# A change to a kernel

A Trainium2 kernel in raw Bass. Each change is traced through the code before it is run; then its result is given, and at the end why.

## The inputs

From the reference program:

~~~python
D_MODEL = 1024
BATCH = 1
SEQ = 256
DEPTH = 1
DEC_BATCH = 8
DEC_SEQ = 1
PAST_LEN = 256
PAGE_SIZE = 128
H_A = 4
DK_A = 128
DV_A = 128
W_A = H_A * DV_A
HGRN_CHUNK = 64
H_B = 4
DK_B = 64
DV_B = 2 * DK_B
QK_B = H_B * 2 * DK_B
W_B = H_B * DV_B
Q_BLOCK = 128
NEG_INF = -1e30
N_EXPERTS = 32
TOP_K = 4
D_FF = D_MODEL
SWIGLU_LIMIT = 7.0
SWIGLU_ALPHA = 1.702
MOE_BLOCK = 128
EPS = 1e-6
IN_SPLITS = (W_A, 2 * W_A, 3 * W_A, 4 * W_A, 4 * W_A + QK_B, 4 * W_A + 2 * QK_B,
             4 * W_A + 2 * QK_B + W_B, 4 * W_A + 2 * QK_B + W_B + D_MODEL)
D_IN = 4 * W_A + 2 * QK_B + W_B + 2 * D_MODEL
kernel_name = 'hgrn2_diffattn_moe_decoder_step'
~~~

The reference program's inputs, by name, type and shape:

~~~text
x_prompt: float32 [1, 256, 1024]
x_sample: float32 [8, 1, 1024]
cache_k: float32 [1, 20, 128, 4, 128]
cache_v: float32 [1, 20, 128, 4, 128]
state_hgrn: float32 [1, 8, 4, 128, 128]
page_table: int32 [8, 2]
c_prompt: float32 [1, 1024]
c_sample: float32 [8, 1024]
w_mod: float32 [1, 1024, 6144]
b_mod: float32 [1, 6144]
g_pre_mix: float32 [1, 1024]
g_post_mix: float32 [1, 1024]
g_pre_ffn: float32 [1, 1024]
g_post_ffn: float32 [1, 1024]
w_in: float32 [1, 1024, 5632]
hgrn_lb: float32 [2, 512]
g_hgrn: float32 [1, 4, 128]
lam_q1: float32 [1, 64]
lam_k1: float32 [1, 64]
lam_q2: float32 [1, 64]
lam_k2: float32 [1, 64]
g_subln: float32 [1, 128]
w_proj_a: float32 [1, 512, 1024]
w_proj_b: float32 [1, 512, 1024]
w_out: float32 [1, 1024, 1024]
w_router: float32 [1, 1024, 32]
b_router: float32 [1, 32]
w_gate_up: float32 [1, 32, 1024, 2048]
b_gate_up: float32 [1, 32, 2048]
w_down: float32 [1, 32, 1024, 1024]
b_down: float32 [1, 32, 1024]
~~~

## The kernel

This version passes the check below. Parts that the changes do not touch are left out, as marked.

~~~python
import math
from contextlib import ExitStack
import numpy as np
import concourse.bass as bass
from concourse import mybir
F32 = mybir.dt.float32
BF16 = mybir.dt.bfloat16
I32 = mybir.dt.int32
U32 = mybir.dt.uint32
ALU = mybir.AluOpType
ACT = mybir.ActivationFunctionType
AX = mybir.AxisListType.X
P = 128
D = 1024
KC = D // P
TP = 256
NS = 8
T = TP + NS
NCH = 3
# ... lines 20 to 22 left out
CHUNK = 64
NHC = TP // CHUNK
# ... lines 25 to 27 left out
E = 32
TOPK = 4
M = 32
MAXB = E + T * TOPK // M + 1
# ... lines 32 to 100 left out
AUX_ORDER = ["vt"] + [f"xt{k}" for k in range(KC)] + ["mt0"] + """
# ... lines 102 to 106 left out
CHUNKS = [2, 0, 1]
AUX = {n: i for i, n in enumerate(AUX_ORDER)}
# ... lines 109 to 111 left out
def build(nc, a, o):
    ctx = ExitStack()
    with ctx:
# ... lines 115 to 117 left out
        def S(name):
            if name not in sems:
                sems[name] = ctx.enter_context(nc.semaphore(name))
            return sems[name]
        big = sb("big", [P, (NSLOT - 1) * UNIT])
# ... lines 123 to 151 left out
        biases = sb("biases", [96, 2 * D], BF16)
        sel = sb("sel", [96, E], BF16)
        zeros = sb("zeros", [96, P], BF16)
# ... lines 155 to 159 left out
        tab = sb("tab", [1, E + 1], I32)
# ... lines 161 to 165 left out
        PB = [ctx.enter_context(nc.psum_tensor(f"PB{i}", [P, 512], F32)) for i in range(8)]
        def C(name, rows=P):
            at, w = CONST[name]
            return cst[0:rows, at:at + w]
        ident = C("ident")
# ... lines 171 to 174 left out
        AQ, FG, LN, GC, KK, KD, ET, OA, OB = (
# ... lines 176 to 196 left out
        xn = wide[:, :].rearrange("p (c d) -> p c d", c=NCH)
# ... lines 198 to 239 left out
        def sv(n, lo=0, hi=None, rows=P, r0=0):
            s, w = sm[n]
            return small[r0:rows, s + lo:s + (w if hi is None else hi)]
        mo = {}
# ... lines 244 to 257 left out
        mask = cst[:, dead + 896:dead + 992].rearrange("p (c e) -> p c e", c=NCH)
# ... lines 259 to 263 left out
        mo["Pg"] = cst[:, dead + 512:dead + 608]
        square = modf[:, 0:D]
        ysq = modf[:, 0:512]
        ffn_scale = [(0, D, gates[:, 0:D])]
        ffn_shift = [(0, 512, tok[:, :]), (512, D, gpost[:, :])]
        ffn_scale_s = [(0, 768, attf[0:NS, :]), (768, D, C("sbias", NS)[:, 0:256])]
        ffn_shift_s = [(0, 512, modf[0:NS, 1024:1536]), (512, D, gpre[0:NS, :])]
        x1r = big[:, 3 * UNIT:3 * UNIT + NCH * D].rearrange("p (c d) -> p c d", c=NCH)
        g2r = big[:, 4 * UNIT:4 * UNIT + 2 * D].rearrange("p (s d) -> p s d", s=2)
        outr = big[:, 5 * UNIT:5 * UNIT + NCH * D].rearrange("p (c d) -> p c d", c=NCH)
        acc_of = {(0, 0): PB[0], (0, 1): PB[1], (1, 0): PB[2], (1, 1): PB[3]}
        GU = PB[4]
        DN, MISC, ACC2 = (PB[5 + ((AUX["pos"] + 1) + i) % 3] for i in range(3))
        def acc(c, half):
            return acc_of[c, half][:, :]
# ... lines 279 to 286 left out
        def aux(name):
            return PB[5 + (AUX[name] + 1) % 3]
        rows_of = [P, P, NS]
# ... lines 290 to 303 left out
        def _(sp):
            wmod = a["w_mod"][0].rearrange("(k p) n -> p k n", p=P)
            win = a["w_in"][0].rearrange("(k p) n -> p k n", p=P)
            def load_pa():
                w = a["w_proj_a"][0].rearrange("(h p) n -> p h n", p=P)
                sp.wait_ge(S("self_ready"), 1)
                sp.wait_ge(S("pd_ready"), H)
                sp.dma_start(pa_tile[0], w[:, :, 0:512]).then_inc(S("pa0_landed"), 16)
                sp.wait_ge(S("ms_ready"), 1)
                sp.dma_start(pa_tile[1], w[:, :, 512:1024]).then_inc(S("pa1_landed"), 16)
            for dst, src in ((vrows[VC:VC + 8, :], a["c_prompt"].rearrange("a (k p) -> (a k) p", p=P)),
                             (vrows[VC + 8:VC + 72, :], a["c_sample"].rearrange("a (k p) -> (a k) p", p=P)),
                             (ident, a["consts"][:, 0:P])):
                sp.dma_start(dst, src).then_inc(S("small_loaded"), 16)
            sp.dma_start(x[:, 0:2, :], a["x_prompt"][0].rearrange("(c p) d -> p c d", p=P)).then_inc(S("x_loaded"), 16)
            for n, u in enumerate(UNITS):
                if n >= 4:
                    sem, value = after_unit(n - 4)
                    sp.wait_ge(S(sem), value)
# ... lines 323 to 337 left out
                sp.dma_start(dst, src).then_inc(S(f"piece{n % 4}_landed"), 16)
            def load_unit(n):
# ... lines 340 to 344 left out
                sp.dma_start(unit_slot(n), src).then_inc(unit_landed(n)[0], 16)
            sp.wait_ge(S("merge_full"), 2 * KC)
            sp.wait_ge(S("st_stored"), 16)
            for h in range(2):
                sp.wait_ge(S(f"s0_{h}_stored"), 32)
            for n in range(4):
                load_unit(n)
            sp.wait_ge(S("merge_free"), 2 * KC)
            load_unit(7)
            sp.wait_ge(S("out_stored"), 32)
            load_unit(8)
            sp.wait_ge(S("yo_full"), 4)
            for n in (4, 5):
                load_unit(n)
            sp.wait_ge(S("x_spilled"), 48)
            sp.wait_ge(S("h2_ready"), NCH)
            sp.wait_ge(S("aux_full"), AUX["xb1"] + 1)
            load_unit(6)
            sp.wait_ge(S("aux_full"), AUX["rt1"] + 1)
            load_unit(9)
            sp.wait_ge(S("tab_ready"), 1)
            for n in range(NSLOT, NLOAD):
                e, u = (n - NSLOT) // NU, (n - NSLOT) % NU
                if n == NSLOT or u == 0:
                    before = sp.value_load(used_tab[0:1, e:e + 1], min_val=0, max_val=NU * MAXB)
                sp.wait_ge(S("w_used"), before + (u + 1))
                load_unit(n)
            before = sp.value_load(used_tab[0:1, E - 2:E - 1], min_val=0, max_val=NU * MAXB)
            sp.wait_ge(S("w_used"), before + NU)
            sp.dma_start(x1r[:, 0:2, :], x_spill[0:TP, :].rearrange("(c p) d -> p c d", p=P)).then_inc(S("x1_back"), 16)
            sp.dma_start(g2r[:, 0, :], bass.AP(g_rows.tensor, 9 * D, [[0, P], [1, D]])).then_inc(S("g2_loaded"), 16)
            for j in range(4):
                cols = slice(j * 256, (j + 1) * 256)
                sp.dma_start(x1r[32 * j:32 * j + NS, 2, 0:256], x_spill[TP:T, cols]).then_inc(S("x1_back"), 16)
                sp.dma_start(g2r[32 * j:32 * j + NS, 1, 0:256], g_rows[1, 1:9, cols]).then_inc(S("g2_loaded"), 16)
            for j in range(2):
                sp.wait_ge(S("final_ready"), 2)
                sp.dma_start(o[1][:, 0, j * 256:(j + 1) * 256], outr[32 * j:32 * j + NS, 2, 0:256]
                             ).then_inc(S("samples_stored"), 16)
            sp.wait_ge(S("samples_stored"), 64)
        @block.gpsimd
        def _(pool):
# ... lines 387 to 445 left out
            for which, (g, first) in enumerate(((1, 0), (2, 2), (1, 2), (2, 0))):
                for i in range(2):
                    j = first + i
# ... lines 449 to 455 left out
            pool.memset(xn[:, 2, :], 0.0).then_inc(S("zeroed"), 1)
            for which, parts in ((3, ffn_scale_s), (2, ffn_shift_s)):
                for lo, hi, dst in parts:
                    pool.dma_start(dst, g_rows[which, 1:9, lo:hi]).then_inc(S("ffn_loaded"), 16)
            for lo, hi, dst in ffn_shift:
                pool.dma_start(dst, bass.AP(g_rows.tensor, 2 * 9 * D + lo, [[0, P], [1, hi - lo]])
                               ).then_inc(S("ffn_loaded"), 16)
            pool.wait_ge(S("merge_free"), 2 * KC)
# ... lines 464 to 480 stand in the diff
                    pool.dma_start(b_down[half][32 * j:32 * j + 32, :], a["b_down"][0, :, half * 512:(half + 1) * 512]
                                   ).then_inc(S("bdown_loaded"), 16)
            pool.wait_ge(S("x1_back"), 80)
            pool.wait_ge(S("scaled"), 1)
            pool.tensor_tensor(outr[:, 0, :], outr[:, 0, :], x1r[:, 0, :], ALU.add).then_inc(S("first_ready"), 1)
        @block.tensor
        def _(pe):
            def begin(name):
                if AUX[name] >= 3:
                    pe.wait_ge(S("aux_free"), AUX[name] - 2)
                return aux(name)
            def full(mm):
                mm.then_inc(S("aux_full"), 1)
# ... lines 494 to 497 left out
            def tr(out, in_, n=P):
                return pe.transpose(out, in_, ident[0:n, 0:n])
            pe.wait_ge(S("small_loaded"), 16 * 8)
            full(tr(begin("vt")[:, 0:NV], vrows[0:NV, :], NV))
# ... lines 502 to 513 left out
            def mods_after(u, half):
                for _ in range(MODS_AFTER[2 * IN_ORDER.index(u) + half]):
                    mod_part(*mods.pop(0))
            def mod_cols(name, g):
# ... lines 518 to 521 left out
                full(mm)
# ... lines 523 to 542 left out
            def in_tok(u, *between):
                names = IN_NAMES[u]
                banks = [proj_bank(n) for n in names]
                for half in range(2):
                    w = unit("in", u, half)
                    for c in range(2):
                        for k in range(KC):
                            mm = pe.matmul(banks[c][:, half * 256:(half + 1) * 256], hT[:, k, c * P:(c + 1) * P],
                                           w[:, k * 256:(k + 1) * 256], start=(k == 0), stop=(k == KC - 1))
                        if half:
                            mm.then_inc(S("proj_full"), 1)
                        for step in between[3 * half + c]:
                            step[0](*step[1:])
                    for k in range(KC):
                        j = k % 4
                        mm = pe.matmul(banks[2][32 * j:32 * j + 32, half * 256:(half + 1) * 256], hT[:, k, T - 32:T],
                                       w[:, k * 256:(k + 1) * 256], start=(k < 4), stop=(k >= 4))
                    mm.then_inc(S("proj_full" if half else "tok_half"), 1)
                    mods_after(u, half)
                    for step in between[3 * half + 2]:
                        step[0](*step[1:])
            def x_T(k):
                bank = begin(f"xt{k}")
                pe.wait_ge(S("xn_ready"), 1)
                for c in range(NCH):
                    n = rows_of[c]
                    mm = tr(bank[:, c * P:c * P + n], xn[0:n, c, k * P:(k + 1) * P], n)
                full(mm)
# ... lines 571 to 621 left out
            def value_rows(name):
                bank = begin(name)
                pe.wait_ge(S("cst_loaded"), 16)
# ... lines 625 to 637 left out
            def outer(h):
                banks = [begin(f"ou{h}{b}") for b in range(2)]
                pe.wait_ge(S("aux_free"), AUX["kks"] + 1)
# ... lines 641 to 667 left out
            def out_b(h):
                bank = begin(f"ob{h}")
                pe.wait_ge(S("aux_free"), AUX[f"pt{h}"] + 1)
# ... lines 671 to 675 left out
            def sample_scores():
                bank = begin("ss")
                pe.wait_ge(S("cst_loaded"), 16)
# ... lines 679 to 699 left out
            def sample_outputs():
                bank = begin("sv")
                pe.wait_ge(S("vals_ready"), 1)
                for h in range(H):
                    mm = pe.matmul(bank[:, h * NS:(h + 1) * NS], vals[:, h * P:(h + 1) * P],
                                   C("onehot_e")[:, h:E:H], start=True, stop=True)
                full(mm)
            def state_outputs():
                bank = begin("so")
                pe.wait_ge(S("vals_ready"), 2)
                for h in range(H):
                    mm = pe.matmul(bank[:, h * NS:(h + 1) * NS], vals[:, h * P:(h + 1) * P],
                                   C("onehot_e")[:, 0:NS], start=True, stop=True)
                full(mm)
            def head_sums(branch, sq):
                for i in range(3):
                    bank = begin(f"n{branch}{i}")
                    pe.wait_ge(S(f"sq{branch}_ready"), 1)
                    full(pe.matmul(bank[:, 0:352], C("ones"), sq[:, i * 352:(i + 1) * 352], start=True, stop=True))
            def logit_consts():
                bank = begin("lc")
                pe.wait_ge(S("wr_loaded"), 32)
                pe.wait_ge(S("aux_free"), AUX["mt1"] + 1)
# ... lines 723 to 727 left out
                full(mm)
# ... lines 729 to 755 left out
            def branch(name, src, first):
                for s in range(KC):
                    if first + s == 2:
# ... lines 759 to 764 left out
                    i = first + s
# ... lines 766 to 791 left out
            def x1_T(c, first, *names):
                n = rows_of[c]
                for i, name in enumerate(names):
                    bank = begin(name)
                    pe.wait_ge(S("x1_half"), first + (2 if c == 2 else i + 1))
                    for q in range(KC // len(names)):
# ... lines 798 to 807 stand in the diff
                        pe.wait_ge(S("x1T0_copied"), k // 4 + 1)
                    else:
                        pe.wait_ge(S("x1T1_ready" if k < 4 else "x1T1_copied"), 1)
                    mm = pe.matmul(bank[0:n, 0:E], hT[:, k, c * P:c * P + n], (wr if c == 2 else wrA)[:, k, :],
                                   start=(k == 0), stop=(k == KC - 1))
                full(mm)
            out_rows(0, 0).then_inc(S("yo_full"), 1)
            pe.wait_ge(S("yt_ready"), 2)
            for i in range(2):
                full(pe.matmul(begin(f"ys{i}")[0:NS, :], samples_of, ytile[:, i * 512:(i + 1) * 512],
                               start=True, stop=True))
            out_rows(0, 1).then_inc(S("yo_full"), 1)
            x1_T(2, 0, "xs")
            out_rows(1, 0).then_inc(S("yo_full"), 1)
            x1_T(0, 2, "xa0", "xa1")
# ... lines 823 to 842 stand in the diff
                for c in range(2):
                    for half in range(2):
                        for j in range(4):
                            rows = slice(32 * j, 32 * j + 32)
                            pe.matmul(acc(c, half)[rows, :], gate_T[rows, c * E:(c + 1) * E], b_down[half][rows, :],
# ... lines 848 to 854 left out
            def gather():
                for c in range(NCH):
                    for j in range(4):
                        by_row = xn[:, c, :].rearrange("t (u g i r) -> t g u r i", u=4, g=4, r=2)[:, j]
                        mm = pe.matmul(MISC[32 * j:32 * j + 32, 0:256], mo["Pm"][:, c * M:(c + 1) * M],
                                       by_row, start=(c == 0), stop=(c == NCH - 1))
                mm.then_inc(S("gathered"), 1)
            def scatter_prompt(last, chunks=(0, 1)):
                for c in chunks:
                    for half in range(2):
                        mm = pe.matmul(acc(c, half), mo["PgT"][64 * half:64 * half + 64, c * P:(c + 1) * P],
                                       mo["y"][64 * half:64 * half + 64, :], start=False, stop=last,
                                       tile_position=(64 * half, 0))
                return mm
            def scatter_samples(last):
                for j in range(4):
                    rows = slice(64 * (j // 2), 64 * (j // 2) + 64)
                    mm = pe.matmul(ACC2[32 * j:32 * j + NS, 0:256], mo["PgT"][rows, TP:T],
                                   mo["y"][rows, (j % 2) * 256:(j % 2 + 1) * 256], start=False, stop=last,
                                   tile_position=(64 * (j // 2), 32 * j))
                mm.then_inc(S("scattered"), 1)
            def gates_T():
                for c in range(NCH):
                    n = rows_of[c]
                    for j in range(4):
# ... lines 880 to 896 stand in the diff
                first = pe.value_load(tab[0:1, e:e + 1], min_val=0, max_val=MAXB)
                last = pe.value_load(tab[0:1, e + 1:e + 2], min_val=1, max_val=MAXB)
                with pe.Fori(first, last) as b:
                    pe.wait_ge(S("xT_ready"), b + 1)
                    pe.wait_ge(S("pgT_ready"), b + 1)
                    for j in range(4):
                        pe.matmul(GU[32 * j:32 * j + 32, :], sel[:, e:e + 1].to_broadcast([96, M]), groups(biases[:, :])[:, j // 2, j % 2],
                                  start=True, stop=False)
                    for u in range(4):
                        pe.wait_ge(*unit_landed(e * NU + u))
                        w = unit_slot(e * NU + u)
                        for r in range(2):
                            for j in range(4):
                                mm = pe.matmul(GU[32 * j:32 * j + 32, :], mo["xT"][:, (2 * u + r) * M:(2 * u + r + 1) * M],
# ... lines 911 to 923 left out
                    for u in range(2):
                        pe.wait_ge(*unit_landed(e * NU + 4 + u))
                        w = unit_slot(e * NU + 4 + u)
                        for r in range(4):
                            for half in range(2):
                                j = 2 * half + r % 2
                                mm = pe.matmul(DN[32 * j:32 * j + 32, :], mo["actT"][:, (4 * u + r) * M:(4 * u + r + 1) * M],
                                               w[:, r * D + half * 512:r * D + (half + 1) * 512],
                                               start=(u == 0 and r < 2), stop=(u == 1 and r >= 2))
                        mm.then_inc(S("w_used"), 1)
            nblocks = pe.value_load(tab[0:1, E:E + 1], min_val=1, max_val=MAXB)
            pe.wait_ge(S("y_ready"), nblocks + 1)
            pe.wait_ge(S("pgT_ready"), nblocks + 1)
# ... lines 937 to 940 left out
            for j in range(4):
                mm = pe.matmul(GU[32 * j:32 * j + 32, 0:1], C("onehot_e"), sv("y2", 4, 5), start=True, stop=True)
            mm.then_inc(S("samples_summed"), 1)
        @block.scalar
        def _(act):
            chain = {}
            def do(ins, sem="act_link"):
                chain[sem] = chain.get(sem, 0) + 1
                ins.then_inc(S(sem), 1)
                act.wait_ge(S(sem), chain[sem])
# ... lines 951 to 961 left out
            for c in range(NCH):
                n = rows_of[c]
                do(act.activation(hTf[0:n, 0:D], x[0:n, c, :], ACT.Square,
                                  accum_out=sv("ssq", c, c + 1, n)))
            do(act.activation(sv("rs"), sv("ssq"), ACT.Sqrt, scale=1.0 / D, bias=eps[:, :]), "rms_ready")
            act.wait_ge(S("vt_ready"), 2)
            do(act.activation(sv("lb", 4, 12), sv("lb", 4, 12), ACT.Exp), "lbe_ready")
            for k in range(KC):
                act.wait_ge(S("aux_full"), AUX[f"xt{k}"] + 1)
                act.wait_ge(S("aux_free"), AUX[f"xt{k}"])
                do(act.activation(hT[:, k, :], aux(f"xt{k}")[:, 0:T], ACT.Copy))
                act.nop().then_inc(S("aux_free"), 1)
# ... lines 974 to 977 left out
            def take(dst, name, j, func=ACT.Copy, **kw):
# ... lines 979 to 986 left out
            def take_rows(name, dst):
                for c in range(2):
                    do(act.activation(dst[:, c, :], bank(f"{name}{c}")[:, :], ACT.Copy), "proj_free")
                if name == "va":
                    act.wait_ge(S("aux_full"), AUX["vbT"] + 1)
                do(act.activation(tok[:, :], bank(f"{name}s")[:, :], ACT.Copy), "proj_free")
            for j in range(H):
                take(QT, "bq", j, scale=0.125)
                if j == 0:
                    act.dma_start(cst[:, P:], a["consts"][:, P:]).then_inc(S("cst_loaded"), 16)
# ... lines 997 to 1027 left out
            do(act.activation(KDf, GCf, ACT.Exp, scale=-1.0), "eg_ready")
# ... lines 1029 to 1038 left out
            act.wait_ge(S("aux_free"), AUX["ob3"] + 1)
            for j in range(KC):
                take(gaT, "ga", j, ACT.Sigmoid)
            for j in range(KC):
# ... lines 1043 to 1045 left out
                if j == 5:
                    act.wait_ge(S("ms_ready"), 1)
                    do(act.activation(GCf, GCf, ACT.Ln, bias=eps[:, :]))
                    do(act.activation(GCf, GCf, ACT.Exp, scale=-0.5), "hrms_ready")
# ... lines 1050 to 1052 left out
            act.wait_ge(S("aux_free"), AUX["na0"])
            for i in range(3):
                act.wait_ge(S("aux_full"), AUX[f"na{i}"] + 1)
                do(act.activation(LNf[:, i * 352:(i + 1) * 352], aux(f"na{i}")[:, 0:352], ACT.Ln, scale=1.0 / DV,
                                  bias=eps[:, :]))
                act.nop().then_inc(S("aux_free"), 1)
            do(act.activation(LNf, LNf, ACT.Exp, scale=-0.5), "hrms_ready")
            def y_square(c, i):
                n = rows_of[c]
                if c == 2:
                    act.wait_ge(S("aux_full"), AUX[f"ys{i}"] + 1)
# ... lines 1064 to 1067 left out
                do(act.activation(ysq[0:n, :], src[0:n, :], ACT.Square,
                                  accum_out=sv("y2", 2 * c + i, 2 * c + i + 1, n)), "squares_ready")
            def x1T_copy(c, i, name):
                act.wait_ge(S("aux_full"), AUX[name] + 1)
                do(act.activation(hT[:, 4 * i:4 * i + 4, c * P:(c + 1) * P],
                                  aux(name)[:, :].rearrange("p (k t) -> p k t", k=4), ACT.Copy), f"x1T{c}_copied")
                act.nop().then_inc(S("aux_free"), 1)
            act.wait_ge(S("rows_stored"), 144)
            for step, c in enumerate(CHUNKS):
                n = rows_of[c]
                y_square(c, 0)
                if c == 1:
                    act.wait_ge(S("aux_free"), AUX["xa0"])
                    for i in range(2):
                        x1T_copy(0, i, f"xa{i}")
                y_square(c, 1)
                act.wait_ge(S("squares_summed"), 2 * step + 1)
                do(act.activation(sv("rs", c, c + 1, n), sv("rs", c, c + 1, n), ACT.Sqrt, scale=1.0 / D,
                                  bias=eps[0:n, :]), "roots_ready")
                for i in range(2):
                    act.wait_ge(S("x1_half"), 2 * step + i + 1)
# ... lines 1089 to 1100 stand in the diff
                do(act.activation(sv("ge", 4 * c, 4 * c + 4, n), sv("top", 8 * c, 8 * c + 4, n), ACT.Exp,
                                  bias=sv("gr", c, c + 1, n), accum_out=sv("gs", c, c + 1, n)), "ge_ready")
            act.wait_ge(S("tab_ready"), 1)
            nblocks = act.value_load(tab[0:1, E:E + 1], min_val=1, max_val=MAXB)
            with act.Fori(0, nblocks) as b:
                act.wait_ge(S("w_used"), b * NU + 4)
                act.activation(mo["sig"], GU[0:64, :], ACT.Sigmoid, scale=ALPHA).then_inc(S("sig_ready"), 1)
                act.wait_ge(S("gates_turned"), b + 2)
                act.activation(mo["PgT"], GU[:, 0:T], ACT.Copy).then_inc(S("pgT_ready"), 1)
                act.wait_ge(S("w_used"), b * NU + NU)
                act.activation(mo["y"], DN[:, :], ACT.Copy).then_inc(S("y_ready"), 1)
# ... lines 1112 to 1115 left out
            for c in range(2):
                for half in range(2):
                    do(act.activation(outr[:, c, half * 512:(half + 1) * 512], acc(c, half), ACT.Square,
                                      accum_out=sv("y2", 2 * c + half, 2 * c + half + 1)), "m2_ready")
                act.wait_ge(S("m2_summed"), c + 1)
                do(act.activation(sv("rs", c, c + 1), sv("ssq", c, c + 1), ACT.Sqrt, scale=1.0 / D,
                                  bias=eps[:, :]), "mrms_ready")
            act.wait_ge(S("samples_summed"), 1)
            do(act.activation(sv("rs", 2, 3), GU[:, 0:1], ACT.Sqrt, scale=1.0 / D, bias=eps[:, :]), "mrms_ready")
# ... lines 1125 to 1139 left out
        def _(dve):
            chain = {}
            def do(ins, sem="dve_link"):
                chain[sem] = chain.get(sem, 0) + 1
                ins.then_inc(S(sem), 1)
                dve.wait_ge(S(sem), chain[sem])
            def bank(name):
                dve.wait_ge(S("aux_full"), AUX[name] + 1)
# ... lines 1148 to 1153 left out
            def stt(out, x0, s, x1, op0, op1, sem="dve_link"):
                do(dve.scalar_tensor_tensor(out, x0, s, x1, op0, op1), sem)
# ... lines 1156 to 1162 left out
            dve.nop().then_inc(S("aux_free"), 1)
            dve.nop().then_inc(S("vt_ready"), 1)
# ... lines 1165 to 1168 left out
            dve.nop().then_inc(S("vt_ready"), 1)
# ... lines 1170 to 1174 left out
            for c in range(NCH):
                n = rows_of[c]
                ts(xn[0:n, c, :], x[0:n, c, :], sv("rs", c, c + 1, n), None, ALU.mult)
            dve.nop().then_inc(S("xn_ready"), 1)
            def mod_rows(g):
# ... lines 1180 to 1189 left out
                else:
                    tt(mod[64:128, g, :], mod[64:128, g, :], gpost[64:128, :], ALU.mult)
                    stt(mod[0:64, g, :], mod[0:64, g, :], 1.0, gpre[:, :], ALU.add, ALU.mult)
                dve.nop().then_inc(S("mod_free"), 1)
# ... lines 1194 to 1202 left out
            def free():
                dve.nop().then_inc(S("aux_free"), 1)
            mod_rows(0)
            b = bank("mt0")
            dve.wait_ge(S("aux_free"), AUX["mt0"])
# ... lines 1208 to 1223 left out
            dve.nop().then_inc(S("lam_dots"), 1)
# ... lines 1225 to 1233 left out
            def rows_out(name, dst, ready=None):
                copy(dst, bank(name)[0:dst.shape[0], 0:dst.shape[1]])
                free()
                if ready:
                    dve.nop().then_inc(S(ready), 1)
            def query(b):
# ... lines 1240 to 1244 left out
                dve.nop().then_inc(S("k_used"), 1)
            def biased(h, m):
# ... lines 1247 to 1254 left out
                dve.nop().then_inc(S("s_ready"), 1)
            def difference(h):
# ... lines 1257 to 1264 left out
                dve.nop().then_inc(S("pd_ready"), 1)
# ... lines 1266 to 1285 left out
            dve.wait_ge(S("cst_loaded"), 16)
# ... lines 1287 to 1305 left out
            dve.nop().then_inc(S("f_ready"), 1)
# ... lines 1307 to 1312 left out
            dve.nop().then_inc(S("gc_ready"), 1)
            probs(1)
            for h in range(H):
                last = GC[:, h, CHUNK - 1:TP:CHUNK].unsqueeze(2).to_broadcast([P, NHC, CHUNK])
                tt(LN[:, h, 0:TP].rearrange("p (c t) -> p c t", c=NHC), last,
                   GC[:, h, 0:TP].rearrange("p (c t) -> p c t", c=NHC), ALU.subtract)
            dve.nop().then_inc(S("gd_ready"), 1)
# ... lines 1320 to 1323 left out
            dve.nop().then_inc(S("hg_qk"), 1)
# ... lines 1325 to 1330 left out
            dve.nop().then_inc(S("self_ready"), 1)
# ... lines 1332 to 1335 left out
            dve.nop().then_inc(S("ss_ready"), 1)
            dve.wait_ge(S("egl_ready"), 1)
            tt(LN[:, :, 0:TP], LN[:, :, 0:TP], KK[:, :, 0:TP], ALU.mult)
            dve.nop().then_inc(S("hg_k2"), 1)
# ... lines 1340 to 1349 left out
            dve.nop().then_inc(S("pair_ready"), 1)
# ... lines 1351 to 1376 left out
            def sample_state(h):
# ... lines 1378 to 1385 left out
                dve.nop().then_inc(S("s0_ready"), 1)
            def head_sum(branch, msf):
# ... lines 1388 to 1391 left out
                dve.nop().then_inc(S("ms_ready"), 1)
            def head_norm(branch, OT, ms, msf):
# ... lines 1394 to 1396 left out
                else:
                    for h in range(H):
                        stt(OT[:, h, :], OT[:, h, :], sv("gsl"), ms[:, h, :], ALU.mult, ALU.mult)
                dve.nop().then_inc(S("oF_ready"), 1)
# ... lines 1401 to 1409 left out
            dve.nop().then_inc(S("state_ready"), 1)
# ... lines 1411 to 1417 left out
            copy(vals, PB[4][:, :], "vals_ready")
# ... lines 1419 to 1426 left out
            dve.nop().then_inc(S("ob_ready"), 1)
# ... lines 1428 to 1439 left out
            copy(vals, PB[4][:, :], "vals_ready")
# ... lines 1441 to 1443 left out
            dve.nop().then_inc(S("oa_ready"), 1)
# ... lines 1445 to 1452 left out
            for h in range(H):
                stt(OA[:, h, :], OA[:, h, :], VT[:, VGA + h:VGA + h + 1], agT[:, h, :], ALU.mult, ALU.mult)
# ... lines 1455 to 1466 left out
            def y_gain(c, i):
                n = rows_of[c]
                dve.wait_ge(S("squares_ready"), 4 * CHUNKS.index(c) + i + 1)
# ... lines 1470 to 1472 left out
                tt(xn[0:n, c, cols], src[0:n, :], G[0:n, c // 2, cols], ALU.mult)
                if c == 2:
                    free()
            def residual(c):
                n = rows_of[c]
                tt(sv("rs", c, c + 1, n), sv("y2", 2 * c, 2 * c + 1, n), sv("y2", 2 * c + 1, 2 * c + 2, n), ALU.add,
                   "squares_summed")
                dve.wait_ge(S("roots_ready"), 2 * CHUNKS.index(c) + 1)
                do(dve.reciprocal(sv("rs", c, c + 1, n), sv("rs", c, c + 1, n)))
                for i in range(2):
                    cols = slice(i * 512, (i + 1) * 512)
# ... lines 1484 to 1496 stand in the diff
                for lo, hi, row in ffn_scale_s if c == 2 else ffn_scale:
                    stt(xn[0:n, c, lo:hi], x[0:n, c, lo:hi], sv("rs2", c, c + 1, n), row, ALU.mult, ALU.mult)
                for lo, hi, row in ffn_shift_s if c == 2 else ffn_shift:
                    tt(xn[0:n, c, lo:hi], xn[0:n, c, lo:hi], row, ALU.add)
                dve.nop().then_inc(S("h2_ready"), 1)
            def read_logits(c):
                n = rows_of[c]
                at = E if c == 2 else 0
                stt(lg[0:n, c, :], bank(f"rt{c}")[0:n, 0:E], sv("rs2", c, c + 1, n), sv("lcon", at, at + E, n),
# ... lines 1506 to 1522 stand in the diff
            residual(2)
            do(dve.memset(cst[:, dead + 512:dead + 1088], 0.0))
            do(dve.memset(zeros[:, :], 0.0), "zeros_ready")
            scale2(2)
# ... lines 1527 to 1531 left out
            dve.nop().then_inc(S("xsT_ready"), 1)
            free()
            scale2(0)
            h2_rows(0)
# ... lines 1536 to 1549 stand in the diff
            eq3 = mo["eq"].rearrange("p (g m) -> p g m", m=M)
            g3 = sv("grel").unsqueeze(2).to_broadcast([P, NCH * TOPK, M])
            ge3 = sv("ge").unsqueeze(2).to_broadcast([P, NCH * TOPK, M])
            eq_sum = mo["eq"].rearrange("p (c k m) -> p c m k", c=NCH, k=TOPK)
            P3 = mo["Pm"].rearrange("p (c m) -> p c m", c=NCH)
            eqG3 = mo["eqG"].rearrange("p (g m) -> p g m", m=M)
            eqG_sum = mo["eqG"].rearrange("p (c k m) -> p c m k", c=NCH, k=TOPK)
            Pg3 = mo["Pg"].rearrange("p (c m) -> p c m", c=NCH)
            pos = bank("pos")[:, 0:NCH * E].rearrange("p (c e) -> p c e", c=NCH)
            stt(sv("first"), pos[:, :, 0], 1.0, mask[:, :, 0], ALU.add, ALU.mult)
            do(dve.scalar_tensor_tensor(P3, C("iota_slot").unsqueeze(1).to_broadcast([P, NCH, M]), 1.0,
                                        sv("first").unsqueeze(2).to_broadcast([P, NCH, M]), ALU.add, ALU.is_equal), "P_ready")
            over = mo["eq"][:, 0:9 * E].rearrange("p (e s) -> p e s", e=E)
            dve.wait_ge(S("totals_full"), 1)
            tt(over, GU[:, 0:E].unsqueeze(2).to_broadcast([P, E, 9]),
# ... lines 1565 to 1578 stand in the diff
            free()
            tt(picked, onehot, place.unsqueeze(2).to_broadcast([P, NCH, TOPK, E]), ALU.mult)
            do(dve.tensor_reduce(sv("g", 0, 2 * TOPK), picked[:, 0:2, :, :].rearrange("p c k e -> p (c k) e"), AX, ALU.add))
            do(dve.tensor_reduce(sv("g", 2 * TOPK, 3 * TOPK, NS), picked[0:NS, 2, :, :], AX, ALU.add))
            copy(sv("grel"), sv("g"))
            do(dve.tensor_tensor(eq3, iota, g3, ALU.is_equal))
            for step, c in enumerate(CHUNKS):
                n = rows_of[c]
# ... lines 1587 to 1589 left out
                pick = picked[:, c, :, :]
                tt(pick[0:n], onehot[0:n, c, :, :], sv("ge", 4 * c, 4 * c + 4, n).unsqueeze(2).to_broadcast([n, TOPK, E]), ALU.mult)
                do(dve.tensor_reduce(lg[0:n, c, :], pick[0:n].rearrange("p k e -> p e k"), AX, ALU.add))
            do(dve.transpose(gate_T, lg.rearrange("p c e -> p (c e)")), "gate_T_ready")
            nblocks = dve.value_load(tab[0:1, E:E + 1], min_val=1, max_val=MAXB)
            with dve.Fori(0, nblocks) as b:
# ... lines 1596 to 1606 left out
                dve.tensor_scalar(mo["lin"], GU[64:128, :], 1.0 + LIMIT, 1.0 - LIMIT, ALU.min, ALU.max
# ... lines 1608 to 1610 left out
                dve.scalar_tensor_tensor(mo["lin"], GU[0:64, :], LIMIT, mo["lin"], ALU.min, ALU.mult
                                         ).then_inc(S("gu_free"), 1)
                dve.wait_ge(S("gu_free"), b + 1)
                for h in range(2):
                    cols = slice(h * 256, (h + 1) * 256)
                    mm = dve.scalar_tensor_tensor(act_rows[64 * h:64 * h + 64, :], mo["sig"][:, cols], SIG_MAX,
                                                  mo["lin"][:, cols], ALU.min, ALU.mult)
                mm.then_inc(S("act_ready"), 1)
                dve.wait_ge(S("act_ready"), b + 1)
                dve.transpose(mo["actT"].rearrange("p (k m) -> p k m", m=M),
                              act_rows.rearrange("p (u i r) -> p u r i", u=2, r=4)).then_inc(S("actT_ready"), 1)
                dve.wait_ge(S("gathered"), b + 2)
                dve.transpose(mo["xT"], MISC[:, 0:256]).then_inc(S("xT_ready"), 1)
            dve.wait_ge(S("x1_back"), 80)
            dve.wait_ge(S("g2_loaded"), 80)
            for c in range(2):
# ... lines 1627 to 1631 left out
                for half in range(2):
                    cols = slice(half * 512, (half + 1) * 512)
                    stt(outr[:, c, cols], acc(c, half), sv("rs", c, c + 1), g2r[:, 0, cols], ALU.mult, ALU.mult)
                if c == 0:
                    dve.nop().then_inc(S("scaled"), 1)
                else:
                    tt(outr[:, c, :], outr[:, c, :], x1r[:, c, :], ALU.add)
                    dve.nop().then_inc(S("final_ready"), 1)
            dve.wait_ge(S("mrms_ready"), 3)
            do(dve.reciprocal(sv("rs", 2, 3), sv("rs", 2, 3)))
            stt(outr[:, 2, 0:256], ACC2[:, 0:256], sv("rs", 2, 3), g2r[:, 1, 0:256], ALU.mult, ALU.mult)
            tt(outr[:, 2, 0:256], outr[:, 2, 0:256], x1r[:, 2, 0:256], ALU.add)
            dve.nop().then_inc(S("final_ready"), 1)
# ... lines 1645 to 1664 left out
~~~

## The check

Each version is built for the chip and then run in the instruction-level simulator with its race detector on. The run must end, and the outputs must be finite and agree with the reference within bounds. A version can fail by a data race, a semaphore race, a deadlock, NaN or inf, wrong values, a read of memory that it has not written, or a refusal by the build. The simulator fills memory that was never written with NaN and refuses most reads of bytes that still belong to an earlier tile.

## Change 1, to the kernel above

~~~diff
--- before.py
+++ after.py
@@ -464,17 +464,18 @@
             for lo, hi, dst in ffn_scale:
                 pool.dma_start(dst, bass.AP(g_rows.tensor, 3 * 9 * D + lo, [[0, P], [1, hi - lo]])
                                ).then_inc(S("ffn_loaded"), 16)
+            pool.wait_ge(S("cst_loaded"), 16)
+            pool.tensor_copy(sel[:, :], C("onehot_e", 96)).then_inc(S("sel_ready"), 1)
             pool.wait_ge(S("x1_ready"), 1)
             pool.dma_start(x_spill[TP:T, :], x[0:NS, 2, :]).then_inc(S("x_spilled"), 16)
             for c in range(2):
                 pool.wait_ge(S("x1_ready"), c + 2)
                 pool.dma_start(x_spill[c * P:(c + 1) * P, :], x[:, c, :]).then_inc(S("x_spilled"), 16)
-            pool.wait_ge(S("cst_loaded"), 16)
-            pool.tensor_copy(sel[:, :], C("onehot_e", 96)).then_inc(S("sel_ready"), 1)
-            pool.wait_ge(S("h2_ready"), NCH)
+            pool.tensor_tensor(xn[:, 1, :], x[:, 1, :], ffn_scale[0][2], ALU.mult).then_inc(S("h2_ready"), 1)
+            pool.wait_ge(S("h2_ready"), NCH + 1)
             for lo, hi, row in ffn_shift:
                 pool.tensor_tensor(xn[:, 1, lo:hi], xn[:, 1, lo:hi], row, ALU.add).then_inc(S("h2_ready"), 1)
-            pool.wait_ge(S("h2_ready"), NCH + 2)
+            pool.wait_ge(S("h2_ready"), NCH + 3)
             pool.wait_ge(S("roots_ready"), 2 * NCH)
             for j in range(4):
                 for half in range(2):
@@ -798,10 +799,17 @@
                         k = 4 * i + q
                         mm = tr(bank[:, q * n:(q + 1) * n], x[0:n, c, k * P:(k + 1) * P], n)
                     full(mm)
+            def keep_busy(bank, n):
+                for _ in range(n):
+                    pe.matmul(bank[:, 2 * P:3 * P], ident, C("ones"), start=True, stop=True)
+            def zero(bank, n):
+                pe.matmul(bank[:, 0:n], zeros[:, :], biases[:, 0:n], start=True, stop=False)
             def logits(c):
                 n = rows_of[c]
                 bank = begin(f"rt{c}")
                 for k in range(KC):
+                    if c == 1 and k == 4:
+                        keep_busy(GU, 3)
                     if c == 2:
                         pe.wait_ge(S("xsT_ready"), 1)
                     elif c == 0:
@@ -823,20 +831,32 @@
             logits(2)
             out_rows(1, 1).then_inc(S("yo_full"), 1)
             logits(0)
+            pe.wait_ge(S("vals_ready"), 2)
+            pe.wait_ge(S("zeros_ready"), 1)
+            for half in range(2):
+                zero(acc(0, half), 512)
+            keep_busy(GU, 8)
             x1_T(1, 4, "xb0", "xb1")
             logits(1)
             bank = begin("pos")
-            for c, blocks in ((2, (2,)), (0, (2, 0)), (1, (2, 0, 1))):
-                for b in blocks:
-                    pe.wait_ge(S("mask_ready"), CHUNKS.index(b) + 1)
-                    mm = pe.matmul(bank[:, c * E:(c + 1) * E], C("tri") if b == c else C("ones"), mask[:, b, :],
-                                   start=(b == blocks[0]), stop=(b == blocks[-1]))
-            full(mm)
-            for b in CHUNKS:
-                mm = pe.matmul(GU[:, 0:E], C("ones"), mask[:, b, :], start=(b == 2), stop=(b == 1))
-            mm.then_inc(S("totals_full"), 1)
-            def zero(bank, n):
-                pe.matmul(bank[:, 0:n], zeros[:, :], biases[:, 0:n], start=True, stop=False)
+            def places(c, b, first, last):
+                return pe.matmul(bank[:, c * E:(c + 1) * E], C("tri") if b == c else C("ones"), mask[:, b, :],
+                                 start=first, stop=last)
+            def totals(b):
+                return pe.matmul(GU[:, 0:E], C("ones"), mask[:, b, :], start=(b == 2), stop=(b == 1))
+            pe.wait_ge(S("mask_ready"), 1)
+            places(2, 2, True, True)
+            places(0, 2, True, False)
+            totals(2)
+            pe.wait_ge(S("mask_ready"), 2)
+            places(0, 0, False, True)
+            places(1, 2, True, False)
+            places(1, 0, False, False)
+            totals(0)
+            keep_busy(MISC, 6)
+            pe.wait_ge(S("mask_ready"), 3)
+            full(places(1, 1, False, True))
+            totals(1).then_inc(S("totals_full"), 1)
             def down_biases():
                 pe.wait_ge(S("bdown_loaded"), 16 * 8)
                 pe.wait_ge(S("gate_T_ready"), 1)
@@ -880,17 +900,16 @@
                         mm = pe.matmul(GU[32 * j:32 * j + 32, c * P:c * P + n], mo["Pg"][0:n, c * M:(c + 1) * M],
                                        ident[0:n, 0:n], start=True, stop=True, tile_position=(0, 32 * j))
                 mm.then_inc(S("gates_turned"), 1)
-            pe.wait_ge(S("zeros_ready"), 1)
-            pe.wait_ge(S("sel_ready"), 1)
-            for c in range(2):
-                for half in range(2):
-                    zero(acc(c, half), 512)
             pe.wait_ge(S("P_ready"), 1)
-            pe.wait_ge(S("h2_ready"), NCH + 2)
+            pe.wait_ge(S("h2_ready"), NCH + 3)
             gather()
+            for half in range(2):
+                zero(acc(1, half), 512)
             pe.wait_ge(S("aux_free"), AUX["rt1"] + 1)
             zero(ACC2, 256)
+            pe.wait_ge(S("sel_ready"), 1)
             pe.wait_ge(S("tab_ready"), 1)
+            keep_busy(GU, 4)
             for e in range(E):
                 if e == 2:
                     down_biases()
@@ -1089,12 +1108,15 @@
                     cols = slice(i * 512, (i + 1) * 512)
                     do(act.activation(square[0:n, cols], x[0:n, c, cols], ACT.Square,
                                       accum_out=sv("s2", 2 * c + i, 2 * c + i + 1, n)), "squares_ready")
+                if c == 1:
+                    act.wait_ge(S("aux_free"), AUX["xb1"])
+                    x1T_copy(1, 1, "xb1")
                 act.wait_ge(S("squares_summed"), 2 * step + 2)
                 do(act.activation(sv("rs2", c, c + 1, n), sv("rs2", c, c + 1, n), ACT.Sqrt, scale=1.0 / D,
                                   bias=eps[0:n, :]), "roots_ready")
-                if c == 1:
-                    act.wait_ge(S("aux_free"), AUX["xb1"])
-                    x1T_copy(1, 1, "xb1")
+            act.wait_ge(S("h2_ready"), NCH)
+            act.wait_ge(S("root_ready"), 1)
+            do(act.activation(xn[:, 1, :], xn[:, 1, :], ACT.Copy, scale=sv("rs2", 1, 2)), "h2_ready")
             for step, c in enumerate(CHUNKS):
                 n = rows_of[c]
                 act.wait_ge(S("top_ready"), step + 1)
@@ -1484,13 +1506,18 @@
                     stt(x[0:n, c, cols], xn[0:n, c, cols], sv("rs", c, c + 1, n), x[0:n, c, cols], ALU.mult, ALU.add,
                         "x1_half")
                 dve.nop().then_inc(S("x1_ready"), 1)
-            def scale2(c):
+            def sum2(c):
                 n = rows_of[c]
                 dve.wait_ge(S("squares_ready"), 4 * CHUNKS.index(c) + 4)
                 tt(sv("rs2", c, c + 1, n), sv("s2", 2 * c, 2 * c + 1, n), sv("s2", 2 * c + 1, 2 * c + 2, n), ALU.add,
                    "squares_summed")
+            def root2(c):
+                n = rows_of[c]
                 dve.wait_ge(S("roots_ready"), 2 * CHUNKS.index(c) + 2)
                 do(dve.reciprocal(sv("rs2", c, c + 1, n), sv("rs2", c, c + 1, n)))
+            def scale2(c):
+                sum2(c)
+                root2(c)
             def h2_rows(c):
                 n = rows_of[c]
                 dve.wait_ge(S("ffn_loaded"), 16 * 7)
@@ -1506,17 +1533,22 @@
                     ALU.mult, ALU.add)
                 dve.wait_ge(S("aux_free"), AUX[f"rt{c}"])
                 free()
-            def route(c):
+            def pick(c):
                 n = rows_of[c]
                 do(dve.max(sv("top", 8 * c, 8 * c + 8, n), lg[0:n, c, :]))
                 ts(sv("gr", c, c + 1, n), sv("top", 8 * c, 8 * c + 1, n), -1.0, None, ALU.mult)
                 dve.nop().then_inc(S("top_ready"), 1)
                 do(dve.max_index(sv("idx", 8 * c, 8 * c + 8, n).bitcast(U32), sv("top", 8 * c, 8 * c + 8, n), lg[0:n, c, :]))
                 copy(sv("idf", 8 * c, 8 * c + 8, n), sv("idx", 8 * c, 8 * c + 8, n).bitcast(U32))
+            def masked(c):
+                n = rows_of[c]
                 tt(onehot[0:n, c, :, :], C("iota_e", n).unsqueeze(1).to_broadcast([n, TOPK, E]),
                    sv("idf", 8 * c, 8 * c + 4, n).unsqueeze(2).to_broadcast([n, TOPK, E]), ALU.is_equal)
                 do(dve.tensor_reduce(mask[0:n, c, :], onehot[0:n, c, :, :].rearrange("p k e -> p e k"), AX, ALU.add),
                    "mask_ready")
+            def route(c):
+                pick(c)
+                masked(c)
             dve.wait_ge(S("zeroed"), 2)
             y_gain(2, 0)
             y_gain(2, 1)
@@ -1536,14 +1568,18 @@
             y_gain(1, 0)
             read_logits(2)
             route(2)
+            do(dve.memset(mo["PgT"], 0.0), "pgT_ready")
+            do(dve.memset(tab[0:1, :], 0))
             y_gain(1, 1)
             residual(1)
             read_logits(0)
             copy(hT[:, 0:4, P:2 * P], bank("xb0")[:, :].rearrange("p (k t) -> p k t", k=4), "x1T1_ready")
             free()
-            route(0)
-            scale2(1)
-            stt(xn[:, 1, :], x[:, 1, :], sv("rs2", 1, 2), ffn_scale[0][2], ALU.mult, ALU.mult, "h2_ready")
+            sum2(1)
+            pick(0)
+            root2(1)
+            dve.nop().then_inc(S("root_ready"), 1)
+            masked(0)
             read_logits(1)
             route(1)
             iota = C("iota_slot").unsqueeze(1).to_broadcast([P, NCH * TOPK, M])
@@ -1565,14 +1601,12 @@
                C("steps").unsqueeze(1).to_broadcast([P, E, 9]), ALU.is_gt)
             do(dve.tensor_reduce(sv("nb"), over, AX, ALU.add))
             do(dve.tensor_tensor_scan(sv("incl"), C("ones")[:, 0:E], sv("nb"), 0.0, ALU.mult, ALU.add))
-            do(dve.memset(tab[0:1, :], 0))
             copy(tab[0:1, 1:E + 1], sv("incl", rows=1))
             ts(used_tab[0:1, :], sv("incl", rows=1), -1.0, float(NU), ALU.add, ALU.mult)
             dve.nop().then_inc(S("tab_ready"), 1)
             dve.wait_ge(S("gathered"), 1)
             dve.transpose(mo["xT"], MISC[:, 0:256]).then_inc(S("xT_ready"), 1)
             do(dve.memset(mo["y"], 0.0), "y_ready")
-            do(dve.memset(mo["PgT"], 0.0), "pgT_ready")
             dve.nop().then_inc(S("gates_turned"), 1)
             tt(sv("cmp"), sv("incl"), sv("nb"), ALU.subtract)
             stt(place, sv("cmp").unsqueeze(1).to_broadcast([P, NCH, E]), float(M), pos, ALU.mult, ALU.add)
~~~

### Trace

1. The diff, in order.
   - Pool: the `sel` copy moves above the spills; Pool gains `xn[:,1,:] = x[:,1,:] * gates`, incrementing `h2_ready`; its waits become `NCH + 1` and `NCH + 3`.
   - PE: `keep_busy` writes columns 256:384 of GU (PB4) or MISC; `zero(acc(0,half))` moves before `x1_T(1)`; the `pos` and totals matmuls are interleaved per mask; `zero(acc(1,half))` moves after `gather`; the `sel_ready` wait moves down.
   - ACT: `x1T_copy(1,1)` moves before the last Sqrt; an in-place Copy on `xn[:,1,:]` is added, with scale `rs2`, incrementing `h2_ready`.
   - DVE: `scale2` and `route` are split; the memsets of `PgT` and `tab` move earlier; `root_ready` is new; the chunk 1 `stt` into xn is removed.

2. Count of `h2_ready`. `h2_rows(2)` and `h2_rows(0)` on DVE give 2. Pool's multiply waits `x1_ready` 3, which DVE raises in `residual(1)` after `h2_rows(0)`, so it makes 3. ACT waits 3 and makes 4 = NCH + 1. Pool's two shift adds make 6 = NCH + 3. PE's gather and Pool's second wait both use 6. Each increment follows the previous one by a wait, so no value is ambiguous.

3. Is `gates` loaded when Pool reads it? Pool has no `ffn_loaded` wait of its own. DVE's `h2_rows(0)` waits `16 * 7`. The loads number 2 + 2 + 2 + 1 = 7, and `x1_ready` 3 comes later on DVE. `residual(1)`'s reads of `xn[:,1,:]` are waited by `do` before that nop. The multiply's operands are all SBUF and legal on Pool. This read is ordered.

4. ACT against DVE. `squares_summed` runs residual(2) 1, scale2(2) 2, residual(0) 3, scale2(0) 4, residual(1) 5, sum2(1) 6. ACT's last wait is 2*2 + 2 = 6. Before it, ACT waits `aux_free` at `AUX["xb1"]`, supplied by DVE's `free()` for xb0, which stands before `sum2(1)`. `root2(1)` waits `roots_ready` 6, then raises `root_ready`; ACT reads `rs2` after it. ACT also needs `h2_ready` 3 from Pool, which needs nothing from ACT beyond the residual roots. There is no cycle here.

5. The name `pick` is a function and is later rebound to an array view. The last call through `route(1)` precedes the rebinding, so this is harmless.

6. PE banks. GU is PB4; DVE copied `vals` out of PB4, and PE now waits `vals_ready` 2 before its first `keep_busy`. The three in `logits(1)` precede the totals group. The four after `tab_ready` follow DVE's `over` read, since `tab_ready` is computed from it. MISC is the aux bank with index pos - 2. With rt1 at pos - 1, as the ACC2 wait suggests, that is xb1's, and `logits(1)` waits `x1T1_copied`, so its reader is done.

7. Accumulation bits. In the pos bank, group 2 completes, group 0 opens and closes before group 1 opens with start. The Trainium skill's PSUM page says a `first_mm` clears the bits over the whole bank on the quadrants it writes, so two open groups here, each opened with start on the same partitions, would break each other; none are open together. The totals group in GU opens on mask 2 and adds masks 0 and 1, with only MISC matmuls in between. It is intact.

8. `zero(acc(0,half))` follows `logits(0)`, which needs x1T0 from `x1_T(0)`, which needs `x1_half` 4, raised after both `y_gain(0)` steps. The bank mapping of `out_rows` is left out; if it is `acc(c, half)`, PB0 and PB1 are drained. `biases` is written in left-out lines. The `zero` matmuls read only `zeros` and `biases`, and PE still waits `sel_ready` before it reads `sel`, so dropping the `sel_ready` wait there exposes nothing printed.

9. Early memset of `PgT`: its address is left out, so overlap with a live buffer such as `square` cannot be decided.

10. Other readers of `h2_ready`: the sync queue has
   `sp.wait_ge(S("x_spilled"), 48)`, `sp.wait_ge(S("h2_ready"), NCH)`, `sp.wait_ge(S("aux_full"), AUX["xb1"] + 1)`, `load_unit(6)`.
   These are the spill of x, the last row computation from x and the last transposes of x. x is spilled and later brought back into `x1r`, so its bytes are reused. The three waits name the readers of x just before unit 6 is loaded.

11. What did value 3 mean before? It came from DVE's `stt(xn[:,1,:], x[:,1,:], ...)` after `scale2(1)`, which waits `squares_ready` 12 and `roots_ready` 6. ACT's two Squares of `x[:,1,cols]` are `squares_ready` 11 and 12. So value 3 also carried the end of ACT's reads.

12. What does value 3 mean now? Pool's multiply follows only `x1_ready` 3. DVE reaches that having waited `squares_ready` up to 4*2 + 2 = 10 and `roots_ready` 5. ACT's Squares start on `x1_half` 5 and 6, the same events that release PE; Pool's `x1_ready` 3 follows them on DVE. Nothing there waits for 11 or 12.

13. Can another wait on SP close it? `x_spilled` 48 comes from Pool's DMAs after `x1_ready` 3. `aux_full` for xb1 comes from PE, which waits `x1_half` 6 and `aux_free` of older aux banks; the xb1 copy on ACT comes after the transposes. `aux_full` of rt1 does follow ACT's Squares, because `logits(1)` waits `x1T1_copied`, but SP takes it only after `load_unit(6)`. So the weight DMA and ACT's `Square` of `x[:,1,512:1024]` have no chain between them.

14. The placement of x in `big` is left out. The purpose of the three waits makes slot 6 over x the likely layout. Pool's long multiply and the spill DMA probably delay the load past the Squares in time, but that is no ordering and a race detector need not accept it.

15. Forecast: counts, accumulation groups and the new xn chain hold. The weakest point is the moved meaning of `h2_ready` 3, which no longer covers ACT's reads of x before unit 6 overwrites them. The other uncertain points, `PgT`'s address and the `out_rows` banks, could also appear as unordered accesses. A data race is the leading expectation, short of certain because the layout is unseen.

Verdict before the run: it fails with a data race (chance of passing: 35 in 100).

### Result

The version failed with a data race.

~~~text
RaceCondition: Single-core race (core 0)
WRITE(big) without proper synchronization with prior op READ(big) which is Activation instruction #119, but this WRITE is only synchronized with Activation instructions through #118. The current op is SDMA packets on HWDGE queue of SP (qSPDynamicHW) engines 0,1,2,3,4,5,6,7,8,9,10,11,12,13,14,15 (#66 on engine 0).
Prior Instruction I-7552 : ACT Activation wait:S[x1_half]>=5 out=[dt.float32@mod_set:[[1536, 128], [1, 512]], dt.float32@small_set+448:[[672, 128], [1, 1]]] in=[dt.float32@big_set+25600:[[36864, 128], [1, 512]], 0, 1, 0] func=ActivationFunctionType.Square  update:S[squares_ready]++1
Current Instruction I-179 :  SP DMACopy wait:S[aux_full]>=76 out=[dt.float32@big_set+24576:[[36864, 128], [1, 4096]]] in=[dt.float32@in_w_gate_up_set+2097152:[[4096, 128], [1, 4096]]] queue=qSPDynamicHW mode=Copy oob_is_err=True cce_op=AluOpType.bypass single_packet=False ant_dge_precooked=True  update:S[w6_landed]+=16
~~~

## Trying a fix

Steps 10 to 13 found this fault. The write into `big` from element 24576 for 4096 is `load_unit(6)` (`w6_landed`); ACT #119 is chunk 1's first `Square`, waiting `x1_half` 5 and reading from 25600. SP needs a later count that follows both Squares.

~~~diff
--- before.py
+++ after.py
@@ -358,5 +358,5 @@
                 load_unit(n)
             sp.wait_ge(S("x_spilled"), 48)
-            sp.wait_ge(S("h2_ready"), NCH)
+            sp.wait_ge(S("h2_ready"), NCH + 1)
             sp.wait_ge(S("aux_full"), AUX["xb1"] + 1)
             load_unit(6)
~~~

Value NCH + 1 comes from ACT's in-place Copy. That follows both chunk 1 Squares on ACT and Pool's multiply, so every printed late read of `x` precedes unit 6. The later two increments follow this count by Pool's own wait. The Copy needs `root_ready` and the xb copies, none of which needs unit 6, so no cycle appears. A later fault hidden by this early stop, such as one in the first expert block, remains the main risk. Chance of passing: 85 in 100.

The patched version passed the check.

The run confirms that the race is gone and no second fault appeared in the simulator; it was not run on a chip. The patch cures the fault. SP now also waits for the xb1 copy, the last Sqrt, DVE's reciprocal and ACT's Copy, so `load_unit(6)` gives up its possible overlap with them. Letting Pool's multiply wait for the Squares would be another place to mend it. All moves of the change stay.

## Why change 1 failed

The deciding rule is the message's: a write must be synchronized with the prior read of the same bytes. The Trainium skill's overview also calls unsynced concurrent access to the same memory a real hazard. Before the change, DVE's wait inside `scale2(1)` protected these bytes, since the removed `stt` raised the count only after it. A chip has no such order either; an early load would put weights into the sum of squares. Whether timing would hide that is not run.

The trace in hindsight. The forecast was right, by the real cause; steps 10 to 13 decided it. Three side remarks are false.

Step 2: "Each increment follows the previous one by a wait". Pool's two shift adds are issued with no wait between them. Only the full count of 6 is waited for after them, so the count still holds.

Step 4: Pool "needs nothing from ACT beyond the residual roots". `x1_ready` 3 follows `scale2(0)` on DVE, which waits `squares_ready` 8 and `roots_ready` 4; these come earlier on ACT, so still no cycle.

Step 7: "with only MISC matmuls in between". `places` matmuls into the pos bank also stand between the totals; GU's group stays intact.

Step 14's layout was a guess; the message confirms that unit 6 lies over x. Steps 6, 8 and 9 rested on left-out lines. The patched version keeps the early `PgT` memset and the moved zeroing, so their doubts are settled for the simulator, not for a chip.

To carry over. When a counted semaphore value comes to be raised by another instruction, on the same engine or another, list every queue that waits on that value and check which earlier reads and writes the old producer was ordered after. Here SP reused x on a count that no longer covered ACT's Squares.
